# A change to a kernel

A Trainium2 kernel in Tile. Each change is traced through the code before it is run; then its result is given, and at the end why.

## The inputs

From the reference program:

~~~python
D_MODEL = 1024
BATCH = 1
SEQ = 512
DEPTH = 1
CHUNK = 64
EPS = 1e-6
POOL_WINDOWS = (2, 4, 8, 16)
POOL_WIDTH = D_MODEL
POOL_GROUP = POOL_WIDTH // len(POOL_WINDOWS)
LRU_WIDTH = D_MODEL
LRU_BLOCKS = 16
LRU_BLOCK = LRU_WIDTH // LRU_BLOCKS
CONV_WIDTH = 4
LRU_C = 8.0
SB_HEADS = 8
SB_HEAD_DIM = 128
SB_WIDTH = SB_HEADS * SB_HEAD_DIM
Q_BLOCK = 128
N_BRANCH = 3
IN_COLS = POOL_WIDTH + LRU_WIDTH + 3 * SB_WIDTH + N_BRANCH * D_MODEL
D_FF = ((8 * D_MODEL + 3 * 256 - 1) // (3 * 256)) * 256
DEPTH_2 = 2
ROPE_THETA = 10000.0
NORM_EPS = 1e-6
F32 = jnp.float32
SSM_HEAD_DIM = 64
SSM_HEADS = D_MODEL // SSM_HEAD_DIM
SSM_INNER = SSM_HEADS * SSM_HEAD_DIM
SSM_STATE = 128
SSM_GROUPS = 2
SSM_CONV_CH = SSM_INNER + 2 * SSM_GROUPS * SSM_STATE
DIFF_HEAD_DIM = 64
DIFF_HEADS = D_MODEL // (2 * DIFF_HEAD_DIM)
DIFF_WIDTH = DIFF_HEADS * 2 * DIFF_HEAD_DIM
EVEN_SIZES = (SSM_INNER, SSM_CONV_CH, SSM_HEADS, DIFF_WIDTH, DIFF_WIDTH, DIFF_WIDTH)
S5_WIDTH = D_MODEL // 2
def setup_inputs(seed=0):
    out = dict(first_inputs(seed))
    for name, value in second_inputs(seed + 1).items():
        if name != "x":
            out[name + "_2"] = value
    return out
def setup_inputs(seed=0):
    import zlib
    import numpy as np
    out = dict(_drawn_inputs(seed))
    spreads = {}
    factors = {'norm_mix': 2.905,
     'b_gate': 8.0,
     'b_rg': 8.0,
     'b_ig': 8.0,
     'q_norm': 8.0,
     'k_norm': 8.0,
     'norm_ffn': 3.538,
     'norm_mix_2': 6.0,
     'ev_conv_b_2': 21.839,
     'ev_d_skip_2': 200.0,
     'ev_gate_norm_2': 32.447,
     'ev_subln_2': 36.679,
     'od_lam_re_2': 64.0,
     'od_lam_im_2': 42.28,
     'od_log_step_2': 49.848,
     'od_b_re_2': 60.496,
     'od_b_im_2': 56.696,
     'od_c_re_2': 59.36,
     'od_c_im_2': 57.288,
     'od_d_skip_2': 49.288,
     'od_b_glu_2': 200.0,
     'od_q_norm_2': 47.436,
     'od_kv_norm_2': 47.797,
     'norm_ffn_2': 7.887,
     'norm_final_2': 191.746}
    for name, (base, spread) in spreads.items():
        noise = np.random.default_rng([zlib.crc32(name.encode()), seed]).standard_normal(out[name].shape)
        drawn = base * np.exp(spread * noise) if base else spread * noise
        out[name] = jnp.asarray(drawn.astype(out[name].dtype))
    for name, factor in factors.items():
        out[name] = (out[name] * factor).astype(out[name].dtype)
    return out
~~~

## The kernel

This version passes the check below. Parts that the changes do not touch are left out, as marked.

~~~python
# ... lines 1 to 4 stand in the diff
import concourse.tile as tile
from concourse import mybir
F32 = mybir.dt.float32
F32R = mybir.dt.float32r
I32 = mybir.dt.int32
AF = mybir.ActivationFunctionType
ALU = mybir.AluOpType
AX = mybir.AxisListType
PSUM = bass.MemoryType.PSUM
DRAM = bass.MemoryType.DRAM
P = 128
S = 512
DM = 1024
KD = 8
FF = 2816
EPS = 1e-6
WINDOWS = (2, 4, 8, 16)
# ... lines 22 to 42 left out
VEC = {}
CST = {}
def _layout(inp):
# ... lines 46 to 103 left out
    w_in = f["w_in"][0]
# ... lines 105 to 160 left out
    ]
    d["s5"] = np.ascontiguousarray(np.concatenate(s5, 1))
    return {k: np.ascontiguousarray(v) for k, v in d.items()}
# ... lines 164 to 169 stand in the diff
        self.wp = e(tc.tile_pool(name="wts", bufs=3))
        self.np_ = e(tc.tile_pool(name="nrm", bufs=2))
        self.sp = e(tc.tile_pool(name="small", bufs=1))
        self.fp = e(tc.tile_pool(name="f", bufs=NT))
        self.ps = e(tc.tile_pool(name="ps", bufs=3, space=PSUM))
        self.vt = self.cp.tile([P, d["vec"].shape[1]], F32, name="vt")
        self.ct = self.cp.tile([P, d["cst"].shape[1]], F32, name="ct")
        nc.scalar.dma_start(out=self.vt, in_=d["vec"])
        nc.scalar.dma_start(out=self.ct, in_=d["cst"])
# ... lines 179 to 184 stand in the diff
        return self.fp.tile([P, S], F32R, tag="t", name="r")
    def v(self, name, i=0, n=1):
        o, _ = VEC[name]
        return self.vt[:, o + i : o + i + n]
    def c(self, name, a=0, b=None):
        o, n = CST[name]
        return self.ct[:, o + a : o + (n if b is None else b)]
    def wsplit(self, src, kt, n):
        nc = self.nc
        raw = self.wp.tile([P, kt * n], F32, tag="wr", name="wr")
        nc.sync.dma_start(out=raw, in_=src)
        hi = self.wp.tile([P, kt, n], F32R, tag="wh", name="wh")
        lo = self.wp.tile([P, kt, n], F32R, tag="wl", name="wl")
        h2 = hi.rearrange("p k n -> p (k n)")
        nc.scalar.copy(out=h2, in_=raw)
# ... lines 200 to 203 left out
    def mm3(self, out, w, xs, k0, start, stop):
        nc = self.nc
        hi, lo = w
        kt = hi.shape[1]
        for k in range(kt):
            xh, xl = xs[k0 + k]
            first, last = start and k == 0, stop and k == kt - 1
            nc.tensor.matmul(out, hi[:, k], xh, start=first, stop=False)
            nc.tensor.matmul(out, hi[:, k], xl, start=False, stop=False)
            nc.tensor.matmul(out, lo[:, k], xh, start=False, stop=last)
    def gemm(self, src, kt, xs, n=P):
# ... lines 215 to 220 stand in the diff
        hi, lo = self.R(), self.R()
        nc.scalar.activation(out=hi, in_=x, func=AF.Copy, scale=g)
        if isinstance(g, float) and g == 1.0:
            nc.vector.tensor_tensor(out=lo, in0=x, in1=hi.bitcast(F32), op=ALU.subtract)
        else:
            nc.vector.scalar_tensor_tensor(
                out=lo, in0=x, scalar=g, in1=hi.bitcast(F32), op0=ALU.mult, op1=ALU.subtract
            )
        return hi, lo
    def rsqrt(self, m, n):
        nc = self.nc
        t = self.np_.tile([P, n], F32, tag="rq_t", name="rq_t")
        y = self.np_.tile([P, n], F32, tag="rq_y", name="rq_y")
# ... lines 234 to 236 left out
        nc.vector.tensor_scalar(
            out=y.bitcast(I32), in0=t.bitcast(I32), scalar1=-1.0, scalar2=float(0x5F3759DF), op0=ALU.mult, op1=ALU.add
        )
        for _ in range(4):
            nc.vector.tensor_tensor(out=t, in0=y, in1=y, op=ALU.mult)
            nc.vector.scalar_tensor_tensor(out=t, in0=m, scalar=-0.5, in1=t, op0=ALU.mult, op1=ALU.mult)
            nc.vector.scalar_tensor_tensor(out=y, in0=t, scalar=1.5, in1=y, op0=ALU.add, op1=ALU.mult)
        return y
    def squares(self, tiles):
        nc = self.nc
        acc = self.T()
        for k, t in enumerate(tiles):
            if k == 0:
                nc.scalar.activation(out=acc, in_=t, func=AF.Square)
            else:
                sq = self.T()
# ... lines 253 to 259 stand in the diff
        for i, a in enumerate(accs):
            for b in range(4):
                nc.tensor.matmul(
                    st[:, i * 4 + b : i * 4 + b + 1], a[:, b * P : (b + 1) * P], self.c("ones", 0, 1),
                    start=True, stop=True,
                )
        m = self.np_.tile([P, 4 * n], F32, tag="rs_m", name="rs_m")
        nc.vector.tensor_scalar(
# ... lines 268 to 274 stand in the diff
        for b in range(4):
            nc.tensor.matmul(
                st[:, b * P : (b + 1) * P], col[:, b : b + 1].to_broadcast([P, P]), self.c("ident"),
                start=True, stop=True,
            )
        t = self.T()
        nc.scalar.copy(out=t, in_=st)
        return t
    def normed(self, g):
        xs = [self.split(self.x[k], self.v(g, k)) for k in range(KD)]
        col, (b,) = self.rstd([self.squares(self.x)], DM)
        return xs, col, b
    def mul(self, out, a, b, eng=None):
        (eng or self.nc.vector).tensor_tensor(out=out, in0=a, in1=b, op=ALU.mult)
    def add(self, out, a, b, eng=None):
        (eng or self.nc.vector).tensor_tensor(out=out, in0=a, in1=b, op=ALU.add)
    def stt(self, out, a, s, b, op0=ALU.mult, op1=ALU.add):
        self.nc.vector.scalar_tensor_tensor(out=out, in0=a, scalar=s, in1=b, op0=op0, op1=op1)
    def ts(self, out, a, s1, s2=None, op0=ALU.mult, op1=ALU.add, eng=None):
        if s2 is None:
            (eng or self.nc.vector).tensor_scalar(out=out, in0=a, scalar1=s1, scalar2=None, op0=op0)
        else:
            (eng or self.nc.vector).tensor_scalar(out=out, in0=a, scalar1=s1, scalar2=s2, op0=op0, op1=op1)
    def act(self, out, a, func, **kw):
        return self.nc.scalar.activation(out=out, in_=a, func=func, **kw)
    def conv(self, out, u, w, b):
        self.act(out, u, AF.Identity, scale=w[3], bias=b)
        for k in range(1, 4):
            self.stt(out[:, k:], u[:, : S - k], w[3 - k], out[:, k:])
# ... lines 304 to 307 left out
    def exp_acc(self, pool, x, n, tag):
        nc = self.nc
        t = [pool.tile([P, n], F32, tag=f"{tag}{i}", name=f"{tag}{i}") for i in range(5)]
        xc, k, r, p, s = t
# ... lines 312 to 331 left out
        self.nc.vector.reciprocal(out=s, in_=s)
# ... lines 333 to 340 left out
    def softplus_acc(self, pool, x, n, tag):
        a = pool.tile([P, n], F32, tag=tag + "a", name=tag + "a")
        self.stt(a, x, -1.0, x, ALU.mult, ALU.min)
        e = self.exp_acc(pool, a, n, tag + "e")
        l = self.log1p_unit(pool, e, n, tag + "l")
        o = pool.tile([P, n], F32, tag=tag + "o", name=tag + "o")
        self.stt(o, x, 0.0, l, ALU.max, ALU.add)
        return o
    def reduce_angle(self, pool, a, n, tag):
        k, kh, kl, o = self.tiles(pool, n, tag, 4)
        self.ts(k, a, 1.0 / (2.0 * math.pi), MAGIC)
        self.ts(k, k, -MAGIC, None, ALU.add)
        self.ts(kh, k, 1.0 / 1024.0, MAGIC)
        self.ts(kh, kh, -MAGIC, None, ALU.add)
        self.stt(kl, kh, -1024.0, k)
        r = a
        rest = 2.0 * math.pi
        for e in (-9, -20, -31):
            c = math.floor(rest * 2.0 ** -e) * 2.0 ** e
            rest -= c
            self.stt(o, kh, -1024.0 * c, r)
            r = o
            self.stt(o, kl, -c, r)
        self.stt(o, k, -rest, o)
        return o
    def sincos(self, pool, a, n, tag, half=False):
        r = self.reduce_angle(pool, a, n, tag)
        pi = float(np.nextafter(np.float32(math.pi), np.float32(0)))
        s, c, t = self.tiles(pool, n, tag + "s", 3)
        self.ts(r, r, -pi, pi, ALU.max, ALU.min)
        self.act(s, r, AF.Sin)
        self.stt(t, r, -1.0, r, ALU.mult, ALU.min)
        self.ts(t, t, math.pi / 2, None, ALU.add)
# ... lines 374 to 377 left out
        self.act(h, r, AF.Sin, scale=0.5)
        return s, c, h
    def first(self):
# ... lines 381 to 438 stand in the diff
                cur, w2 = u, 1
                while w2 < w:
                    nx = self.T()
                    nc.gpsimd.tensor_copy(out=nx[:, :w2], in_=cur[:, :w2])
                    self.add(nx[:, w2:], cur[:, w2:], cur[:, : S - w2])
                    cur, w2 = nx, w2 * 2
                pp = self.T()
                self.stt(pp, cur, 1.0 / w, u, ALU.mult, ALU.subtract)
                self.mul(pp[:, :16], cur[:, :16], self.v("cnt", 16 * g, 16))
                nc.vector.tensor_tensor(out=pp[:, :16], in0=pp[:, :16], in1=u[:, :16], op=ALU.subtract)
                pt.append(self.split(pp))
# ... lines 450 to 473 stand in the diff
                    hi, lo = ws[k // 4]
                    xh, xl = xs[k]
                    nc.tensor.matmul(o, xh[:, bs], hi[:, k % 4], start=k == 0, stop=False)
# ... lines 477 to 540 stand in the diff
        for f0, fn in ((0, 8), (8, 8), (16, 6)):
            acts = []
            for m in range(f0, f0 + fn):
                gt, ut = self.T(), self.T()
                self.mul(gt, self.gemm(d[f"w_g{l}"][m], KD, xs), rb)
                self.act(gt, gt, AF.Silu)
                self.mul(ut, self.gemm(d[f"w_u{l}"][m], KD, xs), rb)
                self.mul(ut, ut, gt)
                acts.append(self.split(ut))
            for m in range(KD):
                ps = self.gemm(d[f"w_d{l}"][m, :, f0 * P : (f0 + fn) * P], fn, acts)
                self.add(self.x[m], self.x[m], ps)
    def rope_tables(self):
        nc = self.nc
        pi = self.T().bitcast(I32)
        nc.sync.dma_start(out=pi, in_=self.d["pos"].to_broadcast([P, S]))
        pf = self.T()
        nc.vector.tensor_copy(out=pf, in_=pi)
        out = []
        for i in range(2):
            a = self.T()
            self.ts(a, pf, self.v("fr", i))
            s, c = self.sincos(None, a, S, "")
            self.ts(s, s, self.v("fr", 2 + i))
            out.append((c, s))
        return out
    def even(self):
        nc, d = self.nc, self.d
        w = d["ev_w"]
        xs, rc, rb = self.normed("norm_mix_20")
        ps = self.ps.tile([P, S], F32, tag="mm", name="mm")
        wh, wl = self.wsplit(d["ev_wdt"][0], KD, 16)
        dts = self.sp.tile([P, 64], F32, name="dts")
        for b in range(4):
            o = ps[:, b * 16 : (b + 1) * 16]
            bs = slice(b * P, (b + 1) * P)
            for k in range(KD):
                xh, xl = xs[k]
                nc.tensor.matmul(o, xh[:, bs], wh[:, k], start=k == 0, stop=False)
                nc.tensor.matmul(o, xh[:, bs], wl[:, k], start=False, stop=False)
                nc.tensor.matmul(o, xl[:, bs], wh[:, k], start=False, stop=k == KD - 1)
            self.stt(dts[:, b * 16 : (b + 1) * 16], o, rc[:, b : b + 1], self.v("dt_bias", 0, 16))
        dt = self.softplus_acc(self.sp, dts, 64, "dsp")
        na = self.exp_acc(self.sp, self.v("a_log", 0, 16), 16, "alg")
        dta = self.sp.tile([P, 64], F32, name="dta")
        for b in range(4):
            cs = slice(b * 16, (b + 1) * 16)
            self.stt(dta[:, cs], dt[:, cs], -1.0, na, ALU.mult, ALU.mult)
        st = self.ps.tile([P, S], F32, tag="st", name="st", bufs=1)
        dec = self.sp.tile([P, 64], F32, name="dec")
        cd = self.sp.tile([P, 64], F32, name="cd")
        nc.tensor.matmul(st[:, :64], self.c("gt"), dta, start=True, stop=True)
        self.act(dec, st[:, :64], AF.Exp)
        nc.tensor.matmul(st[:, 64:128], self.c("ones"), dta, start=True, stop=True)
        self.act(cd, st[:, 64:128], AF.Exp)
        self.mul(dec, dec, dt)
        def conv(ct):
            u, xc = self.T(), self.T()
            self.mul(u, self.gemm(w[8 + ct], KD, xs), rb)
            self.conv(xc, u, [self.v("ev_conv_w", 12 * k + ct) for k in range(4)], self.v("ev_conv_b", ct))
            self.act(xc, xc, AF.Silu)
            return xc
# ... lines 603 to 609 stand in the diff
            t = self.T()
            self.mul(
                t.rearrange("p (c l) -> p c l", c=4),
                ps.rearrange("p (c l) -> p c l", c=4),
# ... lines 614 to 620 stand in the diff
            t = self.T()
            nc.scalar.copy(out=t[:, :384], in_=ps[:, :384])
            btok.append(t)
        xf, xt = [], []
# ... lines 625 to 631 stand in the diff
            t = self.T()
            nc.scalar.copy(out=t, in_=ps)
            xt.append(t)
        def headwise(t, c, i):
            return t[:, c * 16 + 2 * i : c * 16 + 2 * i + 2].unsqueeze(2).to_broadcast([P, 2, 64])
        zs = []
        prev = {}
        for g in range(2):
            for c in range(3):
                xd = self.T()
                for i in range(4):
                    self.mul(
                        xd[:, i * P : (i + 1) * P].rearrange("p (r e) -> p r e", r=2),
                        xt[4 * g + i][:, c * P : (c + 1) * P].rearrange("p (r e) -> p r e", r=2),
# ... lines 646 to 652 stand in the diff
                    nc.scalar.copy(out=t, in_=ps)
                else:
                    self.mul(
                        t.rearrange("p (r e) -> p r e", e=64),
                        prev[g, c].rearrange("p (r e) -> p r e", e=64),
                        cd[:, c * 16 + 8 * g : c * 16 + 8 * g + 8].unsqueeze(2).to_broadcast([P, 8, 64]),
                    )
                    self.add(t, t, ps)
                prev[g, c + 1] = t
            for i in range(4 * g, 4 * g + 4):
                zt = self.T()
                self.mul(zt, self.gemm(w[i], KD, xs), rb)
# ... lines 665 to 667 left out
                self.mul(
                    xd.rearrange("p (c r e) -> p c r e", c=4, r=2),
                    xt[i].rearrange("p (c r e) -> p c r e", c=4, r=2),
                    dt.rearrange("p (c h) -> p c h", c=4)[:, :, 2 * i : 2 * i + 2].unsqueeze(3).to_broadcast([P, 4, 2, 64]),
                )
                mt = []
                for r in range(2):
                    h = 2 * i + r
# ... lines 676 to 687 stand in the diff
                        nc.tensor.matmul(
                            pe[r * 64 : (r + 1) * 64, c * P : (c + 1) * P], lhs, self.c("le"), start=True, stop=True
# ... lines 690 to 696 stand in the diff
                        bc[2 + g][:, c * P : (c + 1) * P], start=True, stop=True,
                    )
                self.mul(e[:, P:], po[:, P:], e[:, P:])
                pd = self.ps.tile([P, S], F32, tag="mm", name="mm")
                for c in range(4):
                    for r in range(2):
                        cs = slice(c * P, (c + 1) * P)
# ... lines 704 to 707 left out
                self.stt(x, x, self.v("ev_d_skip", i), pd)
                self.add(x[:, P:], x[:, P:], e[:, P:])
                self.mul(x, x, zt)
                zs.append(x)
        _, (ra,) = self.rstd([self.squares(zs)], 1024)
        ya = []
        for i in range(8):
            self.stt(zs[i], zs[i], self.v("gate_norm", i), ra, ALU.mult, ALU.mult)
            ya.append(self.split(zs[i]))
        (cos, sin), self.rope32 = self.rope_tables()
        self.mul(cos, cos, rb)
        self.mul(sin, sin, rb)
        lam = self.sp.tile([P, 4], F32, name="lam")
        lt = self.sp.tile([P, 128], F32, name="lt")
        l4 = self.v("lambdas", 0, 256).rearrange("p (a e) -> p a e", a=4)
        for i in range(2):
            self.mul(lt[:, i * 64 : (i + 1) * 64], l4[:, 2 * i], l4[:, 2 * i + 1])
        nc.vector.tensor_reduce(
            out=lam[:, :2], in_=lt.rearrange("p (a e) -> p a e", a=2), axis=AX.X, op=ALU.add
        )
        self.act(lam[:, :2], lam[:, :2], AF.Exp)
        self.stt(lam[:, 2:3], lam[:, 1:2], -LAM_INIT, lam[:, 0:1], ALU.add, ALU.subtract)
        nlam = lam[:, 2:3]
        sg = self.sp.tile([P, 1], F32, name="sg")
        self.ts(sg, self.v("subln"), 1.0 - LAM_INIT)
        vt = self.vtok([d["ev_wv"][c] for c in range(4)], xs, rc)
        scale = 64.0 ** -0.5
        yb = []
        for h in range(8):
            qk = []
            for j in range(2):
                t, t2 = self.T(), self.T()
                ps = self.gemm(w[20 + 8 * j + h], KD, xs)
                nc.scalar.copy(out=t, in_=ps)
# ... lines 742 to 745 left out
                self.add(t, t, t2)
                qk.append(t)
            pts = [self.T() for _ in range(4)]
            for b in range(4):
# ... lines 750 to 756 stand in the diff
                    pr.append(p)
                self.ts(pr[0][:, :n], pr[0][:, :n], sm[:, 1:2])
                self.mul(sm[:, 5:6], sm[:, 5:6], nlam)
                self.stt(pr[0][:, :n], pr[1][:, :n], sm[:, 5:6], pr[0][:, :n])
                self.transposed(pr[0], b, pts)
            o = self.ps.tile([P, S], F32, tag="mm", name="mm")
            for j in range(4):
                nc.tensor.matmul(
                    o[:, P * j :], vt[j][h // 4][:, (h % 4) * P : (h % 4 + 1) * P], pts[j][:, : S - P * j],
                    start=j == 0, stop=j == 3, skip_group_check=True,
                )
            ot, sq = self.T(), self.T()
            nc.scalar.copy(out=ot, in_=o)
            self.act(sq, ot, AF.Square)
            _, (ro,) = self.rstd([sq], 128)
            self.stt(ot, ot, sg, ro, ALU.mult, ALU.mult)
            yb.append(self.split(ot))
        for half, ys in ((0, ya), (1, yb)):
            for m in range(KD):
                ps = self.gemm(d["ev_wo"][m, :, half * 1024 : half * 1024 + 1024], KD, ys)
                self.add(self.x[m], self.x[m], ps)
    def softmax_exp(self, z, n, scale, sm):
# ... lines 779 to 781 left out
        self.ts(sm[:, 2:3], sm[:, 2:3], -scale)
        p = self.T()
        self.act(p[:, :n], z[:, :n], AF.Exp, scale=scale, bias=sm[:, 2:3], accum_out=sm[:, 0:1])
        nc.vector.reciprocal(out=sm[:, 1:2], in_=sm[:, 0:1])
# ... lines 786 to 792 stand in the diff
            nc.scalar.copy(out=pts[j][:, (b - j) * P : (b - j + 1) * P], in_=ps[:, j * P : (j + 1) * P])
    def cmul(self, o, a, b, t, eng=None, conj=False):
        eng = eng or self.nc.vector
        op = (ALU.add, ALU.subtract) if conj else (ALU.subtract, ALU.add)
        tt = eng.tensor_tensor
        tt(out=t[0], in0=a[0], in1=b[0], op=ALU.mult)
        tt(out=t[1], in0=a[1], in1=b[1], op=ALU.mult)
        tt(out=o[0], in0=t[0], in1=t[1], op=op[0])
        tt(out=t[0], in0=a[1], in1=b[0], op=ALU.mult)
        tt(out=t[1], in0=a[0], in1=b[1], op=ALU.mult)
        tt(out=o[1], in0=t[0], in1=t[1], op=op[1])
    def small(self, n):
        self.n_small = getattr(self, "n_small", 0) + 1
        return self.sp.tile([P, n], F32, name=f"sm{self.n_small}")
    def s5_params(self):
        nc, d = self.nc, self.d
        raw = self.small(48)
# ... lines 810 to 814 left out
        s16 = lambda: self.small(16)
        dl = self.exp_acc(self.sp, ls, 16, "s5d")
# ... lines 817 to 819 left out
        th, ab, em, ea = s16(), s16(), s16(), s16()
        self.act(th, x, AF.Tanh, scale=0.5)
        self.stt(ab, th, -1.0, th, ALU.mult, ALU.max)
        self.ts(ab, ab, 1.0, None, ALU.add)
        nc.vector.reciprocal(out=ab, in_=ab)
# ... lines 825 to 847 left out
        nc.vector.reciprocal(out=t[0], in_=t[0])
# ... lines 849 to 866 left out
        pi = lambda i: (sl(pw[0], i), sl(pw[1], i))
        for i in (2, 3, 4):
            self.cmul(pi(i), pi(i // 2), pi(i - i // 2), t)
        pr = (self.small(64), self.small(64))
# ... lines 871 to 884 left out
        for base, n in ((2, 8), (5, 16)):
# ... lines 886 to 898 left out
        for m in range(4):
            w, t1 = (self.T(), self.T()), (self.T(), self.T())
            f = lambda z: z.rearrange("p (i a b) -> p i a b", a=16, b=8)
            sa = [a[:, 4 * m : 4 * m + 4].unsqueeze(3).to_broadcast([P, 4, 16, 8]) for a in tab[1]]
            sb = [a[:, 4 * m : 4 * m + 4].unsqueeze(2).to_broadcast([P, 4, 16, 8]) for a in tab[0]]
            self.cmul([f(z) for z in w], sa, sb, [f(z) for z in t1], nc.gpsimd)
            self.s5_w.append(w)
        self.s5_r = r4
        def table(src, pws, m):
# ... lines 908 to 910 left out
            for g in range(2):
                rows = slice(64 * g, 64 * g + 64)
                f = lambda z: z[rows].rearrange("p (i t g h) -> p i t g h", t=4, g=2, h=16)[:, :, :, g]
                a = [z[rows, 4 * m : 4 * m + 4].unsqueeze(2).to_broadcast([64, 4, 4, 16]) for z in src]
                b = [
                    z[rows].rearrange("p (t i) -> p i t", i=16)[:, 4 * m : 4 * m + 4].unsqueeze(3).to_broadcast([64, 4, 4, 16])
# ... lines 917 to 927 left out
        self.s5_out = [table(ccp, (pw[0][:, 16:80], ncj), m) for m in range(4)]
        self.s5_in = []
        for m in range(4):
# ... lines 931 to 937 stand in the diff
                nc.scalar.copy(out=g, in_=ps)
                r.append(g)
            self.s5_in.append(r)
# ... lines 941 to 947 stand in the diff
                pr_ = 4 * m + i
                o = ps[32 * i : 32 * i + 32]
                for j in range(2):
# ... lines 951 to 959 left out
            nc.scalar.copy(out=kt[:, :P], in_=ps[:, :P])
            for i in range(4):
                for tq in range(4):
                    nc.vector.tensor_copy(
                        out=mt[32 * tq : 32 * tq + 32, i * P + 32 * tq : (i + 1) * P],
                        in_=kt[32 * i : 32 * i + 32, : P - 32 * tq],
                    )
            self.s5_mid.append(mt)
    def s5(self, us, uf):
        nc, d = self.nc, self.d
        ys = []
# ... lines 971 to 977 stand in the diff
                pz.append(ps)
            z, t = (self.T(), self.T()), (self.T(), self.T())
            w = self.s5_w[m]
            self.cmul(z, pz, w, t, conj=True)
            for a in z:
                for i in range(4):
                    cs = slice(i * P, (i + 1) * P)
                    nc.vector.tensor_tensor_scan(
                        out=a[:, cs], data0=self.s5_r[:, 4 * m + i : 4 * m + i + 1].to_broadcast([P, P]), data1=a[:, cs],
                        initial=0.0, op0=ALU.mult, op1=ALU.add,
# ... lines 988 to 994 stand in the diff
                    ps[:, cs], self.s5_mid[m][:, cs], us[m][:, cs], start=True, stop=False, skip_group_check=True
                )
                for j in range(2):
                    nc.tensor.matmul(
                        ps[:, lo + 1 : hi], self.s5_out[m][j][:, cs], xx[j][:, lo : hi - 1],
                        start=False, stop=j == 1, skip_group_check=True,
                    )
            y = self.T()
            for i in range(4):
                for tq in range(4):
                    nc.scalar.copy(
# ... lines 1006 to 1008 left out
            self.stt(y, uf[m], self.v("od_d_skip", m), y)
            ys.append(y)
        for y in ys:
            self.act(y, y, AF.Gelu_apprx_tanh)
        yx = [self.split(y) for y in ys]
        out = []
        for m in range(4):
            g = self.T()
            self.act(g, self.gemm(d["od_glu"][m], 4, yx), AF.Sigmoid, bias=self.v("b_glu", m))
            self.mul(g, g, ys[m])
            out.append(self.split(g))
        return out
    def odd(self):
        nc, d = self.nc, self.d
        w = d["od_w"]
        xs, rc, rb = self.normed("norm_mix_21")
        us, uf = [], []
        for m in range(4):
            ps = self.gemm(w[m], KD, xs)
            f, u = self.T(), self.T()
            self.mul(f, ps, rb)
# ... lines 1030 to 1035 left out
            us.append(u)
            uf.append(f)
        def latent(i0, n, dim, g):
            t = [self.T() for _ in range(n)]
            for i in range(n):
                self.mul(t[i], self.gemm(w[i0 + i], KD, xs), rb)
            col, (b,) = self.rstd([self.squares(t)], dim)
            return [self.split(t[i], self.v(g, i)) for i in range(n)], col, b
        cos, sin = self.rope32
        pk = self.gemm(w[9], KD, xs)
        tk = self.T()
        for q in range(4):
# ... lines 1048 to 1054 stand in the diff
        kv, kvc, kvb = latent(7, 2, 256, "od_kv_norm")
        cq, _, cqb = latent(4, 3, 384, "od_q_norm")
        tabs = []
        for odd in range(2):
            t = self.T()
            n0, r0 = (64, 0) if odd else (0, 64)
            nc.scalar.copy(out=t[n0 : n0 + 64], in_=cqb[n0 : n0 + 64])
            self.mul(t[r0 : r0 + 32], cqb[r0 : r0 + 32], cos[r0 : r0 + 32])
            self.mul(t[r0 + 32 : r0 + 64], cqb[r0 + 32 : r0 + 64], sin[r0 + 32 : r0 + 64])
            tabs.append(t)
        vt = [self.T() for _ in range(4)]
        hi, lo = self.wsplit(d["od_uv"], 2, 512)
        for b in range(4):
            ps = self.ps.tile([P, S], F32, tag="mm", name="mm")
            bs = slice(b * P, (b + 1) * P)
# ... lines 1070 to 1073 left out
            self.act(vt[b], ps, AF.Copy, scale=kvc[:, b : b + 1])
        yc = self.s5(us, uf)
        scale = 96.0 ** -0.5
        yd = []
        for m in range(4):
            pk = self.gemm(d["od_uk"][m], 2, kv)
            o = self.ps.tile([P, S], F32, tag="mm", name="mm")
            for r in range(2):
                h = 2 * m + r
                rows, rest = slice(64 * r, 64 * r + 64), slice(64 - 64 * r, 128 - 64 * r)
                kt, qt = self.T(), self.T()
                self.mul(kt[rows], pk[rows], kvb[rows])
                nc.gpsimd.tensor_copy(out=kt[rest], in_=krot[rest])
                self.mul(qt, self.gemm(d["od_uq"][h], 3, cq), tabs[r])
# ... lines 1088 to 1094 stand in the diff
                    self.ts(p[:, :n], p[:, :n], sm[:, 1:2])
                    self.transposed(p, b, pts)
                for j in range(4):
                    nc.tensor.matmul(
                        o[rows, P * j :], vt[j][:, h * 64 : (h + 1) * 64], pts[j][:, : S - P * j],
                        start=j == 0, stop=j == 3, skip_group_check=True,
                    )
            yd.append(self.split(o))
        for m in range(KD):
            self.add(self.x[m], self.x[m], self.gemm(d["od_wo"][m], KD, yc + yd))
    def final(self):
        _, (rb,) = self.rstd([self.squares(self.x)], DM)
        for m in range(KD):
            o = self.T()
            self.stt(o, self.x[m], self.v("norm_final", m), rb, ALU.mult, ALU.mult)
# ... lines 1110 to 1150 left out
~~~

## The check

Each version is built for the chip and then run in the instruction-level simulator with its race detector on. The run must end, and the outputs must be finite and agree with the reference within bounds. A version can fail by a data race, a semaphore race, a deadlock, NaN or inf, wrong values, a read of memory that it has not written, or a refusal by the build. The simulator fills memory that was never written with NaN and refuses most reads of bytes that still belong to an earlier tile. Tile gives a tile its slot at its first write; tiles of one tag take their slots in the order in which the code first writes them, while other ready work may be reordered; a deadlock over slots is found when the kernel is built.

## Change 1, to the kernel above

~~~diff
--- before.py
+++ after.py
@@ -1,4 +1,5 @@
 import math
+from collections import deque
 from contextlib import ExitStack
 import numpy as np
 import concourse.bass as bass
@@ -164,6 +165,7 @@
 class Net:
     def __init__(self, tc, d, out, ctx):
         self.tc, self.nc, self.d, self.out = tc, tc.nc, d, out
+        self.lanes = []
         nc = self.nc
         e = ctx.enter_context
         self.cp = e(tc.tile_pool(name="const", bufs=1))
@@ -179,6 +181,28 @@
         self.x = [self.cp.tile([P, S], F32, name=f"x{k}") for k in range(KD)]
         for k in range(KD):
             nc.sync.dma_start(out=self.x[k], in_=d["xT"][k])
+    def lane(self, rate):
+        ln = [deque(), rate, 0.0]
+        self.lanes.append(ln)
+        return ln
+    def tick(self, w=1.0):
+        for ln in self.lanes:
+            ln[2] += ln[1] * w
+            while ln[2] >= 1.0 and self.step(ln):
+                ln[2] -= 1.0
+            if not ln[0]:
+                ln[2] = 0.0
+    def step(self, ln):
+        while ln[0]:
+            try:
+                next(ln[0][0])
+                return True
+            except StopIteration:
+                ln[0].popleft()
+        return False
+    def drain(self, ln):
+        while self.step(ln):
+            pass
     def T(self):
         return self.fp.tile([P, S], F32, tag="t", name="t")
     def R(self):
@@ -215,6 +239,7 @@
         w = self.wsplit(src, kt, n)
         ps = self.ps.tile([P, S], F32, tag="mm", name="mm")
         self.mm3(ps, w, xs, 0, True, True)
+        self.tick(kt / KD)
         return ps
     def split(self, x, g=1.0):
         nc = self.nc
@@ -253,7 +278,7 @@
                 nc.scalar.activation(out=sq, in_=t, func=AF.Square)
                 nc.vector.tensor_tensor(out=acc, in0=acc, in1=sq, op=ALU.add)
         return acc
-    def rstd(self, accs, dim):
+    def rstd(self, accs, dim, rows=None):
         nc = self.nc
         n = len(accs)
         st = self.ps.tile([P, S], F32, tag="st", name="st", bufs=1)
@@ -268,7 +293,9 @@
             out=m, in0=st[:, : 4 * n], scalar1=1.0 / dim, scalar2=EPS, op0=ALU.mult, op1=ALU.add
         )
         col = self.rsqrt(m, 4 * n)
-        return col, [self.bcast(col[:, 4 * i : 4 * i + 4]) for i in range(n)]
+        return col, [
+            self.bcast(col[:, 4 * i : 4 * i + 4]) if rows is None or i in rows else None for i in range(n)
+        ]
     def bcast(self, col):
         nc = self.nc
         st = self.ps.tile([P, S], F32, tag="st", name="st", bufs=1)
@@ -381,58 +408,74 @@
         tc, nc, d = self.tc, self.nc, self.d
         win = d["w_in"]
         xs, rc, rb = self.normed("norm_mix")
+        lru, att = self.lane(0.8), self.lane(2.0)
+        gqk = self.small(1)
+        self.stt(gqk, self.v("q_norm"), 128.0 ** -0.5, self.v("k_norm"), ALU.mult, ALU.mult)
+        nl = self.small(KD)
+        self.ts(nl, self.v("lru_lambda", 0, KD), -1.0)
+        c4 = self.softplus_acc(self.sp, nl, KD, "lsp")
+        self.ts(c4, c4, 4.0)
         def gates(b):
             g = [self.T() for _ in range(KD)]
             for m in range(KD):
                 self.mul(g[m], self.gemm(win[32 + 8 * b + m], KD, xs), rb)
-            for m in range(KD):
-                last = self.act(g[m], g[m], AF.Sigmoid, bias=self.v("b_gate", 8 * b + m))
-            return g, last
+                self.act(g[m], g[m], AF.Sigmoid, bias=self.v("b_gate", 8 * b + m))
+            return g
         def branch(b, ys, g, merged):
             for m in range(KD):
                 self.mul(g[m], self.gemm(d["w_branch"][b, m], KD, ys), g[m])
                 if merged:
                     self.add(merged[m], merged[m], g[m])
-        nl = self.sp.tile([P, KD], F32, name="nl")
-        self.ts(nl, self.v("lru_lambda", 0, KD), -1.0)
-        c4 = self.softplus_acc(self.sp, nl, KD, "lsp")
-        self.ts(c4, c4, 4.0)
-        hl = []
-        for h in range(2):
+        hl = [None] * KD
+        def rglru(us):
             th_t, gx_t = [], []
-            for m in range(4 * h, 4 * h + 4):
+            for m, u in enumerate(us):
                 wg = self.np_.tile([P, 2, P], F32, tag="wg", name="wg")
                 nc.sync.dma_start(out=wg[:, 0], in_=d["w_rg"][:, m * P : (m + 1) * P])
                 nc.sync.dma_start(out=wg[:, 1], in_=d["w_ig"][:, m * P : (m + 1) * P])
-                ps = self.gemm(win[8 + m], KD, xs)
-                u, xc = self.T(), self.T()
-                self.mul(u, ps, rb)
+                xc = self.T()
                 self.conv(xc, u, [self.v("conv_w", 8 * k + m) for k in range(4)], self.v("conv_b", m))
-                pr = self.ps.tile([P, S], F32, tag="at", name="at", bufs=4)
+                yield
+                pr, pi = self.at(), self.at()
                 nc.tensor.matmul(pr, wg[:, 0], xc, start=True, stop=True)
-                pi = self.ps.tile([P, S], F32, tag="at", name="at", bufs=4)
                 nc.tensor.matmul(pi, wg[:, 1], xc, start=True, stop=True)
-                th = self.T()
+                th, gx = self.T(), self.T()
                 self.act(th, pr, AF.Sigmoid, bias=self.v("b_rg", m))
                 self.act(th, th, AF.Tanh, scale=c4[:, m : m + 1])
-                gx = self.T()
                 self.act(gx, pi, AF.Sigmoid, bias=self.v("b_ig", m))
                 self.mul(gx, gx, xc)
                 th_t.append(th)
                 gx_t.append(gx)
-            for th, gx in zip(th_t, gx_t):
+                yield
+            sq_t = []
+            for th in th_t:
                 sq = self.T()
                 self.act(sq, th, AF.Sqrt)
+                sq_t.append(sq)
+            yield
+            for m in range(KD):
+                th, gx, sq = th_t[m], gx_t[m], sq_t[m]
                 self.ts(th, th, 1.0, None, ALU.add)
-                nc.vector.reciprocal(out=th, in_=th)
+                for c in (0, 256):
+                    nc.vector.reciprocal(out=th[:, c : c + 256], in_=th[:, c : c + 256])
+                yield
                 self.stt(sq, sq, 2.0, th, ALU.mult, ALU.mult)
                 self.mul(sq, sq, gx)
                 self.ts(th, th, 2.0, -1.0)
                 nc.vector.tensor_tensor_scan(out=gx, data0=th, data1=sq, initial=0.0, op0=ALU.mult, op1=ALU.add)
-                hl.append(gx)
+                hl[m] = self.split(gx)
+                yield
+        us = []
+        for m in range(KD):
+            u = self.T()
+            self.mul(u, self.gemm(win[8 + m], KD, xs), rb)
+            us.append(u)
+            if m == 0:
+                lru[0].append(rglru(us))
+        vt = self.vtok([d["w_v"][c] for c in range(4)], xs, rc)
         ypool = []
-        for g, w in enumerate(WINDOWS):
-            pt = []
+        def pool(g):
+            w, pt = WINDOWS[g], []
             for t in range(2):
                 u = self.T()
                 self.mul(u, self.gemm(win[2 * g + t], KD, xs), rb)
@@ -450,24 +493,40 @@
             for t in range(2):
                 ps = self.gemm(d["w_pool"][g, t], 2, pt)
                 ypool.append(self.split(ps, self.v("pool_scale", 2 * g + t)))
-        merged, _ = gates(0)
+        ysb = [None] * KD
+        merged = None
+        for h in range(KD):
+            qk = []
+            for j in range(2):
+                t = self.T()
+                self.mul(t, self.gemm(win[16 + 8 * j + h], KD, xs), rb)
+                qk.append(t)
+            att[0].append(self.stick(h, qk, gqk, vt, ysb))
+            if h < 4:
+                pool(h)
+            if h == 5:
+                merged = gates(0)
         branch(0, ypool, merged, None)
-        g1, _ = gates(1)
-        branch(1, [self.split(h) for h in hl], g1, merged)
-        vt = self.vtok([d["w_v"][c] for c in range(4)], xs, rc)
-        g2, last = gates(2)
-        ysb = self.stick(xs, rb, vt, last)
+        g1 = gates(1)
+        self.drain(lru)
+        branch(1, hl, g1, merged)
+        g2 = gates(2)
+        self.drain(att)
         branch(2, ysb, g2, merged)
         mg = [self.split(t) for t in merged]
         for m in range(KD):
             self.add(self.x[m], self.x[m], self.gemm(d["w_out"][m], KD, mg))
+    def at(self):
+        return self.ps.tile([P, S], F32, tag="at", name="at", bufs=4)
+    def mm(self):
+        return self.ps.tile([P, S], F32, tag="mm", name="mm")
     def vtok(self, src, xs, rc):
         nc = self.nc
         out = [[self.T(), self.T()] for _ in range(4)]
         for c, sc in enumerate(src):
             ws = [self.wsplit(sc[kh], 4, 256) for kh in range(2)]
             for b in range(4):
-                ps = self.ps.tile([P, S], F32, tag="mm", name="mm")
+                ps = self.mm()
                 o = ps[:, :256]
                 bs = slice(b * P, (b + 1) * P)
                 for k in range(KD):
@@ -477,64 +536,61 @@
                     nc.tensor.matmul(o, xh[:, bs], lo[:, k % 4], start=False, stop=False)
                     nc.tensor.matmul(o, xl[:, bs], hi[:, k % 4], start=False, stop=k == KD - 1)
                 self.act(out[b][c // 2][:, (c % 2) * 256 : (c % 2 + 1) * 256], o, AF.Copy, scale=rc[:, b : b + 1])
+                self.tick(0.5)
         return out
-    def stick(self, xs, rb, vt, after):
-        tc, nc, win = self.tc, self.nc, self.d["w_in"]
-        qg = self.sp.tile([P, 1], F32, name="qg")
-        self.ts(qg, self.v("q_norm"), 128.0 ** -0.5)
-        with tc.issue_after(after.ins):
-            pre = nc.scalar.preload_act_table_set("natural_log_exp_and_others")
-        out = []
-        for h in range(8):
-            qk, sq = [], []
-            for j in range(2):
-                t, s = self.T(), self.T()
-                self.mul(t, self.gemm(win[16 + 8 * j + h], KD, xs), rb)
-                qk.append(t)
-                self.act(s, t, AF.Square)
-                sq.append(s)
-            _, (rq, rk) = self.rstd(sq, 128)
-            self.stt(qk[0], qk[0], qg, rq, ALU.mult, ALU.mult)
-            self.stt(qk[1], qk[1], self.v("k_norm"), rk, ALU.mult, ALU.mult)
-            q, k = qk
-            acc, ws = None, [None] * 4
-            for j in range(3, -1, -1):
-                n, c0 = S - P * j, P * j
-                z = self.ps.tile([P, S], F32, tag="at", name="at", bufs=4)
-                zz = z[:, :n]
-                nc.tensor.matmul(zz, k[:, c0 : c0 + P], q[:, c0:], start=True, stop=True)
-                sp, e1 = self.T(), self.T()
-                self.act(e1[:, :n], zz, AF.Abs)
-                with tc.issue_after(pre.ins):
-                    self.act(e1[:, :n], e1[:, :n], AF.Exp, scale=-1.0)
-                    self.act(e1[:, :n], e1[:, :n], AF.Ln, bias=1.0)
-                self.stt(sp[:, :n], zz, 0.0, e1[:, :n], ALU.max, ALU.add)
-                self.mul(sp[:, :P], sp[:, :P], self.c("lt"))
-                nc.tensor.matmul(zz, self.c("ntri"), sp[:, :n], start=False, stop=acc is None, skip_group_check=True)
-                if acc is not None:
-                    nc.tensor.matmul(
-                        z[:, P:n], self.c("nones"), acc[:, : n - P], start=False, stop=True, skip_group_check=True
-                    )
-                w = self.T()
-                self.ts(z[:, :P], z[:, :P], 0.0, None, ALU.min)
-                self.act(w[:, :n], zz, AF.Exp)
+    def stick(self, h, qk, gqk, vt, out):
+        nc = self.nc
+        q, k = qk
+        sq = []
+        for t in qk:
+            s = self.T()
+            self.act(s, t, AF.Square)
+            sq.append(s)
+        col, (_, rk) = self.rstd(sq, 128, (1,))
+        nrq = self.np_.tile([P, 4], F32, tag="nrq", name="nrq")
+        self.ts(nrq, col[:, 0:4], -1.0)
+        self.stt(k, k, gqk, rk, ALU.mult, ALU.mult)
+        yield
+        ws = []
+        for b in range(4):
+            n = P * (b + 1)
+            z = self.at()
+            nc.tensor.matmul(z[:, :n], q[:, b * P : n], k[:, :n], start=True, stop=True)
+            keep, w, e = self.T(), self.T(), self.T()
+            self.act(keep[:, :n], z[:, :n], AF.Sigmoid, scale=nrq[:, b : b + 1])
+            self.act(w[:, :n], z[:, :n], AF.Sigmoid, scale=col[:, b : b + 1])
+            for t, f in ((keep, 1.0), (w, 0.0)):
                 nc.gpsimd.affine_select(
-                    out=w[:, :P], in_=w[:, :P], pattern=[[1, P]], compare_op=ALU.is_gt, fill=0.0,
-                    base=0, channel_multiplier=-1,
+                    out=t[:, b * P : n], in_=t[:, b * P : n], pattern=[[-1, P]], compare_op=ALU.is_gt, fill=f,
+                    base=0, channel_multiplier=1,
                 )
-                ws[j] = w
-                if j > 0:
-                    if acc is not None:
-                        self.add(sp[:, P:n], sp[:, P:n], acc[:, : n - P])
-                    acc = sp
-            yp = self.ps.tile([P, S], F32, tag="mm", name="mm")
-            for j in range(4):
-                nc.tensor.matmul(
-                    yp[:, P * j :], vt[j][h // 4][:, (h % 4) * P : (h % 4 + 1) * P], ws[j][:, : S - P * j],
-                    start=j == 0, stop=j == 3, skip_group_check=True,
+            nc.vector.tensor_tensor_scan(
+                out=e[:, n - 2 :: -1], data0=keep[:, n - 1 : 0 : -1], data1=self.c("ones", 0, 1).to_broadcast([P, n - 1]),
+                initial=1.0, op0=ALU.mult, op1=ALU.mult,
+            )
+            self.mul(w[:, : n - 1], w[:, : n - 1], e[:, : n - 1])
+            ws.append(w)
+            yield
+        yield from self.weighted(ws, [vt[j][h // 4][:, (h % 4) * P : (h % 4 + 1) * P] for j in range(4)], self.mm())
+        out[h] = self.split(self.last_o)
+    def weighted(self, ws, vs, o, rows=slice(0, P)):
+        nc = self.nc
+        pts = []
+        for j in range(4):
+            ps = self.at()
+            for b in range(j, 4):
+                nc.tensor.transpose(
+                    ps[:, (b - j) * P : (b - j + 1) * P], ws[b][:, j * P : (j + 1) * P], self.c("ident")
                 )
-            out.append(self.split(yp))
-        return out
+            t = self.T()
+            nc.scalar.copy(out=t[:, : S - P * j], in_=ps[:, : S - P * j])
+            pts.append(t)
+            yield
+        for j in range(4):
+            nc.tensor.matmul(
+                o[rows, P * j :], vs[j], pts[j][:, : S - P * j], start=j == 0, stop=j == 3, skip_group_check=True
+            )
+        self.last_o = o
     def ffn(self, l, g):
         d = self.d
         xs, _, rb = self.normed(g)
@@ -603,7 +659,7 @@
         bc = [conv(8 + i) for i in range(4)]
         cbm, btok = [], []
         for g in range(2):
-            ps = self.ps.tile([P, S], F32, tag="at", name="at", bufs=4)
+            ps = self.at()
             for c in range(4):
                 cs = slice(c * P, (c + 1) * P)
                 nc.tensor.matmul(ps[:, cs], bc[g][:, cs], bc[2 + g][:, cs], start=True, stop=True)
@@ -614,7 +670,7 @@
                 self.c("le").unsqueeze(1).to_broadcast([P, 4, P]),
             )
             cbm.append(t)
-            ps = self.ps.tile([P, S], F32, tag="at", name="at", bufs=4)
+            ps = self.at()
             for c in range(3):
                 cs = slice(c * P, (c + 1) * P)
                 nc.tensor.transpose(ps[:, cs], bc[g][:, cs], self.c("ident"))
@@ -625,7 +681,7 @@
         for i in range(8):
             x = conv(i)
             xf.append(x)
-            ps = self.ps.tile([P, S], F32, tag="at", name="at", bufs=4)
+            ps = self.at()
             for c in range(4):
                 cs = slice(c * P, (c + 1) * P)
                 nc.tensor.transpose(ps[:, cs], x[:, cs], self.c("ident"))
@@ -646,7 +702,7 @@
                         headwise(dec, c, 4 * g + i),
                         nc.gpsimd,
                     )
-                ps = self.ps.tile([P, S], F32, tag="at", name="at", bufs=4)
+                ps = self.at()
                 nc.tensor.matmul(ps, btok[g][:, c * P : (c + 1) * P], xd, start=True, stop=True)
                 t = self.T()
                 if c == 0:
@@ -676,12 +732,12 @@
                     tl, m = self.T(), self.T()
                     for c in range(4):
                         self.ts(tl[:, c * P : (c + 1) * P], self.c("le"), dta[:, c * 16 + h : c * 16 + h + 1])
-                    ps = self.ps.tile([P, S], F32, tag="at", name="at", bufs=4)
+                    ps = self.at()
                     nc.tensor.matmul(ps, self.c("gt"), tl, start=True, stop=True)
                     self.act(m, ps, AF.Exp)
                     self.mul(m, m, cbm[g])
                     mt.append(m)
-                pe = self.ps.tile([P, S], F32, tag="at", name="at", bufs=4)
+                pe = self.at()
                 for c in range(1, 4):
                     for r in range(2):
                         lhs = dta[:, c * 16 + 2 * i + r : c * 16 + 2 * i + r + 1].to_broadcast([P, 64])
@@ -690,7 +746,7 @@
                         )
                 e = self.T()
                 self.act(e[:, P:], pe[:, P:], AF.Exp)
-                po = self.ps.tile([P, S], F32, tag="at", name="at", bufs=4)
+                po = self.at()
                 for c in range(1, 4):
                     nc.tensor.matmul(
                         po[:, c * P : (c + 1) * P], prev[g, c][:, (i % 4) * P : (i % 4 + 1) * P],
@@ -750,7 +806,7 @@
                 n = P * (b + 1)
                 pr, nm, sm = [], [], self.np_.tile([P, 8], F32, tag="sm", name="sm")
                 for j in range(2):
-                    z = self.ps.tile([P, S], F32, tag="at", name="at", bufs=4)
+                    z = self.at()
                     hs = slice(64 * j, 64 * j + 64)
                     nc.tensor.matmul(z[:, :n], qk[0][hs, b * P : (b + 1) * P], qk[1][hs, :n], start=True, stop=True)
                     p = self.softmax_exp(z, n, scale, sm[:, 4 * j : 4 * j + 4])
@@ -786,7 +842,7 @@
         return p
     def transposed(self, p, b, pts):
         nc = self.nc
-        ps = self.ps.tile([P, S], F32, tag="at", name="at", bufs=4)
+        ps = self.at()
         for j in range(b + 1):
             nc.tensor.transpose(ps[:, j * P : (j + 1) * P], p[:, j * P : (j + 1) * P], self.c("ident"))
         for j in range(b + 1):
@@ -931,7 +987,7 @@
             o = table(bbp, pr, m)
             r = []
             for z in o:
-                ps = self.ps.tile([P, S], F32, tag="at", name="at", bufs=4)
+                ps = self.at()
                 for i in range(4):
                     nc.tensor.transpose(ps[:, i * P : (i + 1) * P], z[:, i * P : (i + 1) * P], self.c("ident"))
                 g = self.T()
@@ -941,7 +997,7 @@
         bd, cd = [diag(z) for z in bbp], [diag(z) for z in ccp]
         self.s5_mid = []
         for m in range(4):
-            ps = self.ps.tile([P, S], F32, tag="at", name="at", bufs=4)
+            ps = self.at()
             kt, mt = self.T(), self.T()
             nc.gpsimd.memset(mt, 0.0)
             for i in range(4):
@@ -971,7 +1027,7 @@
         for m in range(4):
             pz = []
             for j in range(2):
-                ps = self.ps.tile([P, S], F32, tag="at", name="at", bufs=4)
+                ps = self.at()
                 for i in range(4):
                     cs = slice(i * P, (i + 1) * P)
                     nc.tensor.matmul(ps[:, cs], self.s5_in[m][j][:, cs], us[m][:, cs], start=True, stop=True)
@@ -988,7 +1044,7 @@
                     )
             xx = (self.T(), self.T())
             self.cmul(xx, z, w, t)
-            ps = self.ps.tile([P, S], F32, tag="at", name="at", bufs=4)
+            ps = self.at()
             for i in range(4):
                 cs, lo, hi = slice(i * P, (i + 1) * P), i * P, (i + 1) * P
                 nc.tensor.matmul(
@@ -1048,7 +1104,7 @@
             rows = slice(32 * q, 32 * q + 32)
             self.mul(tk[rows], rb[rows], (sin if q % 2 else cos)[rows])
         self.mul(tk, tk, pk)
-        ps = self.ps.tile([P, S], F32, tag="at", name="at", bufs=4)
+        ps = self.at()
         nc.tensor.matmul(ps, self.c("krot"), tk, start=True, stop=True)
         krot = self.T()
         nc.scalar.copy(out=krot, in_=ps)
@@ -1088,7 +1144,7 @@
                 pts = [self.T() for _ in range(4)]
                 for b in range(4):
                     n = P * (b + 1)
-                    z = self.ps.tile([P, S], F32, tag="at", name="at", bufs=4)
+                    z = self.at()
                     nc.tensor.matmul(z[:, :n], qt[:, b * P : (b + 1) * P], kt[:, :n], start=True, stop=True)
                     sm = self.np_.tile([P, 8], F32, tag="sm", name="sm")
                     p = self.softmax_exp(z, n, scale, sm)
~~~

### Trace

**Step 1. Hunks in order.**
- Import of `deque`; `self.lanes = []`.
- `lane`, `tick`, `step`, `drain`: build-time Python that decides where generator code is emitted. `gemm` now calls `self.tick(kt / KD)`.
- `rstd` takes `rows`, and skips some `bcast` calls.
- `first`: `gqk`, `nl`, `c4` in the small pool; `rglru` as a generator; `us`, `vtok`, `pool(g)`, eight `stick` generators, `gates(0)` at `h == 5`, then branches and drains. Tags `t`, `wg`, `at` (4 banks) and `mm` (3 banks) are touched.
- `at()`, `mm()` helpers; `vtok` ticks 0.5 per block.
- `stick`/`weighted` rewritten: transposed layout, sigmoids, a reversed product scan, transposes. New tag `nrq` in the nrm pool.
- The remaining hunks replace `self.ps.tile(... "at" ...)` by `self.at()`.
- No hunk changes `NT`, the count of slots of tag `t`.

**Step 2. Can a generator be re-entered?** `tick` calls `next`, which would raise if a running generator reached `gemm`. `rglru` and `stick` use `self.at()`, `self.T()`, `split` and raw matmuls, never `gemm`. No re-entry.

**Step 3. Can `rglru(us)` overtake the growing list?** At `m == 0` the tick finds an empty queue and resets the credit. Gemm m=1 gives 0.8 and no step; m=2 gives 1.6, so one step (conv of u0); m=3 gives 1.4, the second half for u0. Two steps are used per element and at most 0.8 granted per gemm. After m=7 the credit is 5.6, so 5 steps: u0 and u1 finished, u2 convolved. The list stays ahead, and is complete before `vtok`.

**Step 4. Scan arithmetic.** For b=0, n=128: output `e[:, 126::-1]` has 127 entries, `keep[:, 127:0:-1]` has 127, and the broadcast is `n - 1`. e[s] becomes the product of keep from s+1 to 127. `w[:, n-1]` is not multiplied, whose product is empty. The select keeps p − s > 0 and fills keep with 1 and w with 0, so the diagonal is excluded in both. 1 − sigmoid(z) = sigmoid(−z) fits `nrq`. The norm weights enter k as q_norm·k_norm/√128, with rk per column and rq as row scale. The values agree with the old softplus form.

**Step 5. Operands.** The transposes write fp32 PSUM from fp32 SBUF. `affine_select` on GpSimd touches SBUF tiles only. Reciprocal in halves of 256 covers 0..511. `ws[b][:, j*P:]` is read only for b ≥ j, inside n. Nothing unwritten is read.

**Step 6. PSUM rings.** `at` holds z in `stick`, then one ps per j in `weighted`; each is consumed at once. `rglru` holds two, with no yield before their reads. `self.mm()` is called early, but its first write is the final matmul group. No cycle from PSUM alone.

**Step 7. What budget do the `t` slots have?** `NT` itself is not printed, but what it can be is bounded. The Trainium skill's SBUF page gives 224 KiB per partition less 16 KiB of descriptor scratch, about 208 KiB. Printed fixed users:
- wts: tags `wr`, `wh`, `wl`, each 8·128·4 = 4096 B, times 3 bufs: 36864 B.
- x: 8 · 2048 = 16384 B.
- cst: ident, ones, gt, le, lt, ntri, nones, krot, each 128 columns: about 4096 B.

This leaves about 152 KiB, or at most 76 tiles of 2048 B, before vec, nrm, `wg` and the small pool are counted. So NT ≤ 76, and really several fewer.

**Step 8. Lane progress up to `gates(0)`.** Recurrence lane: 33 yielding steps in all (16 + 1 + 16). About 12 are done after `vtok` (5.6 + 6.4). Each h from 0 to 3 has weight 2 + 2 + 0.5 = 4.5, hence 3.6 steps: 26.4 after h=3. h=4 brings 28, h=5's q/k 29.6, `gates(0)` 36. It is finished, and `hl` holds 8 pairs, 16 tiles.

Attention lane: 9 yields per stick. Each h<4 gives 5 steps in `pool` and 4 in the next q/k: 9. At h=4's append, sticks 0 to 3 have reached their last yield. q/k of h=5 gives 4 steps and `gates(0)` 16, so sticks 4 and 5 end. `ysb` holds 6 pairs, 12 tiles.

**Step 9. Live tiles when stick 6 runs.** After `gates(0)`, h=6 and h=7 write q and k. Stick 6 gets 4 steps in h=7's gemms; `branch(0, ypool, ...)` then gives 2 steps per gemm: 6 after m=0, 8 after m=1, 9 and the finish after m=2. Held at that stage:
- xs 16 and rb 1, still read by `gates(1)` and `gates(2)`: 17.
- vt, only the `h // 4 == 1` half: 4 (the other half ended with stick 3).
- hl: 16, awaiting `branch(1, ...)`.
- ypool: 16, awaiting the last gemm of branch 0.
- ysb: 12.
- merged: 8.

The sum is 73. Stick 6's block b=3 is reached with its fifth step, after q7 and k7 would normally be written or in the m=0 tick: 75 with those two. At its scan `ws` holds 3, and `keep`, `w`, `e` are 3 more: 81.

**Step 10. Could reordering release something sooner?** ypool's last reader is gemm m=7, which allocates no `t` tile. It does need an `mm` tile, and `mm` tiles are first written in code order. Stick 6's `o` is written in the m=2 tick, before the gemm of m=3. So m=7 cannot precede stick 6's finish, and stick 6 cannot finish without its `t` tiles. hl and xs are read only after branch 0. The 81 tiles are therefore needed at once against at most 76 slots: the new tile waits for a release that comes only after it.

**Step 11. Was the old code near this?** The old `stick` held xs/rb 17, vt 8, merged 8, g2 8, up to 14–16 outputs and about ten working tiles, roughly 66. ypool and hl were gone by then. The new order keeps both alive beside attention outputs, which is where the growth comes from. The old figure fits under 76, so it is consistent with a passing base.

**Step 12. Weighing.** The values, re-entry, list growth and PSUM rings close. The slot count does not: interleaving keeps 81 tiles of tag `t` live where the printed pools leave room for at most 76. The pool size was not raised, so allocation itself should fit, and the scheduler should find the wait cycle while building. The forecast is a slot deadlock. The remaining doubt is only in the unprinted value of NT and the hand count.

Verdict before the run: it deadlocks (chance of passing: 12 in 100).

### Result

The version deadlocked.

~~~text
DeadlockException: Deadlock detected!
Tile t_2937 (needed by I-2944, InstTensorScalarPtr from kernel.py::567) is waiting for a slot of tag 't' (without tag= or offset=, a tile's tag is its name) of pool 'f' (bufs=67); all of that tag's slots are held by r_101, r_102, r_105, r_106, r_109, r_110, r_113, r_114, r_117, r_118, r_121, r_122, r_1355, r_1356, r_1385, r_1386, r_1543, r_1544, r_1706, r_1707, r_1710, r_1711, r_1740, r_1741, r_1872, r_1873, r_1880, r_1881, r_2048, r_2049, r_2078, r_2079, r_2118, r_2119, r_2218, r_2219, r_2226, r_2227, r_2400, r_2401, r_2430, r_2431, r_2470, r_2471, r_2570, r_2571, r_2665, r_2666, r_2796, r_27 [cut]
Tile mm_3081 (needed by I-3082, InstMatmult from kernel.py::235) is waiting for a slot of tag 'mm' (without tag= or offset=, a tile's tag is its name) of pool 'ps' (bufs=3); all of that tag's slots are held by mm_2908, mm_2967, mm_3034.
Tile wh_3194 (needed by I-3196, InstTensorCopy from kernel.py::223) is waiting for a slot of tag 'wh' (without tag= or offset=, a tile's tag is its name) of pool 'wts' (bufs=3); all of that tag's slots are held by wh_3077, wh_3119, wh_3161.
Tile wr_3370 (needed by I-3371, InstDMACopy from kernel.py::219) is waiting for a slot of tag 'wr' (without tag= or offset=, a tile's tag is its name) of pool 'wts' (bufs=3); all of that tag's slots are held by wr_3192, wr_3225, wr_3312.
If the tiles on a line above must be live at the same time, raise bufs= for their tag or give some of them another tag.
  line 1202, in kernel: with tile.TileContext(nc) as tc:
~~~

## Trying a fix

Steps 9 and 10 found this fault: `t_2937`, wanted by I-2944 in `stick`, finds all `bufs=67` slots of tag `t` held. The holder list is cut; its printed part is all `r_` split tiles. The three `mm` holders match step 10. `ypool` and `hl` must release earlier.

~~~diff
--- before.py
+++ after.py
@@ -464,5 +464,5 @@
                 self.ts(th, th, 2.0, -1.0)
                 nc.vector.tensor_tensor_scan(out=gx, data0=th, data1=sq, initial=0.0, op0=ALU.mult, op1=ALU.add)
-                hl[m] = self.split(gx)
+                hl[m] = gx
                 yield
         us = []
@@ -505,10 +505,11 @@
             if h < 4:
                 pool(h)
-            if h == 5:
+            if h == 3:
                 merged = gates(0)
-        branch(0, ypool, merged, None)
-        g1 = gates(1)
-        self.drain(lru)
-        branch(1, hl, g1, merged)
+                branch(0, ypool, merged, None)
+            if h == 4:
+                g1 = gates(1)
+                self.drain(lru)
+                branch(1, [self.split(t) for t in hl], g1, merged)
         g2 = gates(2)
         self.drain(att)
~~~

`ypool` ends at h=3 and `hl` at h=4. The last split for branch 1 holds xs and rb 17, vt 4, merged 8, g1 8, ysb 10, hl and its splits 17: 64 of 67. The third pool can exceed 67 in strict code order, but the recurrence scans write no new tile and can run ahead to free `th` and `sq`. Risks are that margin and a fault the deadlock hid, such as the reversed scan. Chance of passing: 82 in 100.

The patched version passed the check.

The patched version passed in the simulator, not on a chip. The run confirms that consuming `ypool` at h=3 and `hl` at h=4 cures the slot wait; it proves neither the hand count nor either hunk alone. The sticks stay interleaved, but branch 0, branch 1 and the q/k gemms of h=4 and h=5 now meet an empty attention queue. In change 1 the gemms of branch 0 carried steps of sticks 6 and 7, and branch 1 already met an empty queue.

The try says that the three `mm` holders match step 10, but they do not. Step 10 is about the gemms of branch 0 and the `o` of stick 6. By their numbers the holders are results of `gates(0)`, which wait for `self.mul(g[m], ...)` to write tiles of tag `t` behind `t_2937`.

## Why change 1 failed

The deciding rule is stated with the check: tiles of one tag are first written in code order, so a reader behind the waiting write, which itself needs such a tile or a bank held behind it, cannot free a slot. Before the change, `branch(0, ypool, merged, None)` and branch 1 both ended before `vtok` and `stick` wrote their first tiles; `vt`, the eight tiles of `g2`, the working tiles of `stick` and `ysb` came after. In change 1 the readers of `ypool` stand in `branch(0, ypool, merged, None)`, behind the first writes of `g[m]` in `gates(0)`, and those of `g[3]` to `g[7]` stand behind the `e` tile that waits in the scan of `stick`.

On a chip. The build stops while the instructions are being ordered, so no program exists and nothing reaches a chip.

The trace in hindsight. Steps 9 and 10 decided it. Their counts of 73, 75 and 81 are for stick 6, but with 67 slots the wait comes sooner: the tile numbers in the message point to stick 5 during `gates(0)`, likely its block b=0.

Step 10, "hl and xs are read only after branch 0": xs is also read before it, by `gates(0)` and the q/k gemms. Step 11, "vt 8" beside 14–16 outputs: only the `h // 4 == 1` half, 4 tiles, is live then.

Step 7 rested on left-out sizes of the constants; its bound of 76 held. The message settles the open doubt about `NT`: 67. The patched version keeps `NT` and passes, so moving the readers earlier, together with keeping `hl` unsplit until branch 1, was enough without more slots.

To carry over. When generators interleave phases that share one tag, add up every tile still awaiting its last reader at each point of emission.
